# A change to a kernel

A Trainium2 kernel in raw Bass. Each change is traced through the code before it is run; then its result is given, and at the end why.

## The inputs

From the reference program:

~~~python
D_MODEL = 1024
BATCH = 1
SEQ = 512
DEPTH = 2
CHUNK = 64
N_META = 16
N_MIXERS = 2
D_FF = 4 * D_MODEL
EPS = 1e-6
M_HEADS = 8
M_DQK = D_MODEL // (2 * M_HEADS)
M_DV = D_MODEL // M_HEADS
M_QK = M_HEADS * M_DQK
M_V = M_HEADS * M_DV
M_IN = 2 * M_QK + 2 * M_V + 2 * M_HEADS
M_CHUNK = 64
A_HEADS = 8
A_DH = D_MODEL // (2 * A_HEADS)
A_DV = 2 * A_DH
Q_BLOCK = 128
SUBLN_EPS = 1e-5
N_MLSTM = (DEPTH + 1) // 2
N_DIFF = DEPTH // 2
kernel_name = "hybrid_mlstm_diffattn_stream_encoder"
_drawn_inputs = setup_inputs
def setup_inputs(seed: int = 0) -> dict:
    key = jax.random.key(seed)
    ks = jax.random.split(key, 16)
    nrm = jax.random.normal
    f32 = jnp.float32
    x = nrm(ks[0], (BATCH, SEQ, D_MODEL), f32)
    meta_tokens = nrm(ks[1], (N_META, D_MODEL), f32)
    norm_gains = 1.0 + 0.02 * nrm(ks[2], (DEPTH, 2, D_MODEL), f32)
    mlstm_w_in = nrm(ks[3], (N_MLSTM, D_MODEL, M_IN), f32) * D_MODEL ** -0.5
    ig_bias = 0.1 * nrm(ks[4], (N_MLSTM, M_HEADS), f32)
    fg_bias = jnp.linspace(3.0, 6.0, M_HEADS, dtype=f32)[None, :] + 0.1 * nrm(ks[5], (N_MLSTM, M_HEADS), f32)
    mlstm_b_gate = jnp.concatenate([ig_bias, fg_bias], axis=-1)
    mlstm_head_gain = 1.0 + 0.02 * nrm(ks[6], (N_MLSTM, M_V), f32)
    mlstm_w_out = nrm(ks[7], (N_MLSTM, M_V, D_MODEL), f32) * M_V ** -0.5
    diff_w_in = nrm(ks[8], (N_DIFF, D_MODEL, 3 * D_MODEL), f32) * D_MODEL ** -0.5
    diff_lambda = 0.1 * nrm(ks[9], (N_DIFF, 4, A_DH), f32)
    diff_head_gain = 1.0 + 0.02 * nrm(ks[10], (N_DIFF, A_HEADS * A_DV), f32)
    diff_w_out = nrm(ks[11], (N_DIFF, A_HEADS * A_DV, D_MODEL), f32) * (A_HEADS * A_DV) ** -0.5
    mlp_w_up = nrm(ks[12], (DEPTH, D_MODEL, D_FF), f32) * D_MODEL ** -0.5
    mlp_w_down = nrm(ks[13], (DEPTH, D_FF, D_MODEL), f32) * D_FF ** -0.5
    final_gain = 1.0 + 0.02 * nrm(ks[14], (D_MODEL,), f32)
    return {"x": x, "meta_tokens": meta_tokens, "norm_gains": norm_gains,
            "mlstm_w_in": mlstm_w_in, "mlstm_b_gate": mlstm_b_gate,
            "mlstm_head_gain": mlstm_head_gain, "mlstm_w_out": mlstm_w_out,
            "diff_w_in": diff_w_in, "diff_lambda": diff_lambda,
            "diff_head_gain": diff_head_gain, "diff_w_out": diff_w_out,
            "mlp_w_up": mlp_w_up, "mlp_w_down": mlp_w_down, "final_gain": final_gain}
def setup_inputs(seed=0):
    import zlib
    import numpy as np
    out = dict(_drawn_inputs(seed))
    spreads = {}
    factors = {'mlstm_head_gain': 5.08, 'diff_lambda': 8.0, 'diff_head_gain': 7.245, 'final_gain': 2.853}
    for name, (base, spread) in spreads.items():
        noise = np.random.default_rng([zlib.crc32(name.encode()), seed]).standard_normal(out[name].shape)
        drawn = base * np.exp(spread * noise) if base else spread * noise
        out[name] = __import__('jax').numpy.asarray(drawn.astype(out[name].dtype))
    for name, factor in factors.items():
        out[name] = (out[name] * factor).astype(out[name].dtype)
    return out
~~~

## The kernel

This version passes the check below. Parts that the changes do not touch are left out, as marked.

~~~python
from contextlib import ExitStack
import math
import concourse.bass as bass
from concourse import mybir
ALU = mybir.AluOpType
ACT = mybir.ActivationFunctionType
AX = mybir.AxisListType
F32 = mybir.dt.float32
F32R = mybir.dt.float32r
BF16 = mybir.dt.bfloat16
ds = bass.ds
P = 128
D = 1024
NMETA = 16
X = 512
T = NMETA + X
HALF = T // 2
CB = D // P
FF = 4096
GROUPS = FF // D
HEADS = 8
DQK = 64
GATE_COL = 3072
# ... lines 24 to 32 left out
AHEAD = 2
MISSED = [(7, 6), (14, 12)]
CAME = [(0, 0, 0), (9, 9, 8)]
U_IN0, U_OUT0, U_MLP0 = 0, 24, 32
U_IN1, U_OUT1, U_MLP1 = 96, 120, 128
U_END = 192
ALL = [(0, HALF), (HALF, HALF)]
SEQ = [(NMETA, X)]
B_SUM = 6
# ... lines 42 to 53 left out
B_Q1 = 3
TILES0 = [(0, 128), (128, 128), (256, 128), (384, 128), (512, 16)]
TILES1 = [(16, 128), (144, 128), (272, 128), (400, 128), (0, 16)]
def wait(eng, sem, value):
    if not isinstance(value, int) or value > 0:
        eng.wait_ge(sem, value)
# ... lines 60 to 68 left out
def exists(h):
    return not isinstance(h, int) or 0 <= h < HEADS
def program(nc, a, out):
    with ExitStack() as ctx:
        cursor = [(nc.sbuf_base + 63) // 64 * 64]
        limit = nc.sbuf_usable_end
        def place(name, shape, dt, where, end):
            size = 2 if dt == BF16 else 4
            for n in shape[1:]:
                size *= n
            size = (size + 31) // 32 * 32
            assert where[0] + size <= end, (name, where[0] + size - end)
            t = nc.alloc_sbuf_tensor_at(name, shape, dt, offset=where[0])
            where[0] += size
            return t
        def new(name, shape, dt=F32):
            return place(name, shape, dt, cursor, limit)
        h = new("h", [P, CB, T])
        y_at = cursor[0]
        yh = new("yh", [P, CB, T], F32R)
        yl = new("yl", [P, CB, T], F32R)
        y_end = a_at = cursor[0]
        ah = new("ah", [P, CB, T], F32R)
        al = new("al", [P, CB, T], F32R)
        a_end = cursor[0]
# ... lines 94 to 96 left out
        tbuf = new("tbuf", [P, T])
        abuf = new("abuf", [P, T])
        acc = new("acc", [P, T])
        rb = new("rb", [P, T])
        ident = new("ident", [P, P])
        ones = new("ones", [P, P])
        causal = new("causal", [P, P])
        head_mean = new("head_mean", [P, P])
        gains = new("gains", [P, 48])
        gain_rows = new("gain_rows", [48, P])
        eps_d = new("eps_d", [P, 1])
        eps_s = new("eps_s", [P, 1])
        bias_i = new("bias_i", [HEADS, 1])
        bias_f = new("bias_f", [64, 1])
        stat = new("stat", [P, 2, 8])
        lam = new("lam", [P, 8])
# ... lines 113 to 118 stand in the diff
        meta_in = place("meta_in", [NMETA, D], F32, w0, limit)
        w0 = [arena]
        qkf, vf0, nf = (place(n, [P, T], F32, w0, limit) for n in ("qkf", "vf0", "nf"))
# ... lines 122 to 127 left out
        gx, gabs, gexp, gln, glf, gone = (place(n, [64, T], F32, w0, a_end)
                                          for n in ("gx", "gabs", "gexp", "gln", "glf", "gone"))
        gi, gb, gu, gm, gnm = (place(n, [HEADS, T], F32, w0, a_end) for n in ("gi", "gb", "gu", "gm", "gnm"))
        graw = place("graw", [P, CB, 16], F32, w0, a_end)
        gwh = place("gwh", [P, CB, 40], F32R, w0, a_end)
        gwl = place("gwl", [P, CB, 40], F32R, w0, a_end)
# ... lines 134 to 136 left out
        vf1 = place("vf1", [P, T], F32, w0, limit)
# ... lines 138 to 140 left out
        vth1 = [place(f"vth1{par}", [P, 5, P], F32, w0, limit) for par in range(2)]
        att = place("att", [P, 4, X], F32, w0, limit)
        att_meta = place("att_meta", [NMETA, X], F32, w0, limit)
        attn = place("attn", [P, 4, T], F32, w0, limit)
# ... lines 145 to 151 stand in the diff
        sqf = place("sqf", [P, D], F32, w0, limit)
        ps = ctx.enter_context(nc.psum_tensor("ps", [P, 8, 512], F32))
        gate_rows = nc.dram_tensor("gate_rows", [2 * HEADS, T], F32).ap()
        def sem(name):
            return ctx.enter_context(nc.semaphore(name))
        def sems(names):
            return [sem(n) for n in names.split()]
# ... lines 159 to 168 stand in the diff
        relu_done, sqa_done, ah_done, a_ready = sems("relu_done sqa_done ah_done a_ready")
        gate_mm, gate_dve, gate_act, u_t, ucol_rd = sems("gate_mm gate_dve gate_act u_t ucol_rd")
        stack_hi, stack_lo, v_t, vth_rd, dpre, dexp, dready, emn_done = sems(
            "stack_hi stack_lo v_t vth_rd dpre dexp dready emn_done")
        s_done, p_ready, pv_done, den_done, num_rd, den_sq, x_rd, ssq_done, t_rd = sems(
# ... lines 174 to 179 stand in the diff
            "qhi_done qlo_done khi_done klo_done v_t1 vt_rd1 meta_t meta_rd")
        pv_done1, pv_rd1, ssq_done1, hln_done1, rs_rd1, z_mul1, zh_rd1 = sems(
            "pv_done1 pv_rd1 ssq_done1 hln_done1 rs_rd1 z_mul1 zh_rd1")
        sc_done = [sem(f"sc_done{c}") for c in range(2)]
        max_done = [sem(f"max_done{c}") for c in range(2)]
# ... lines 185 to 188 left out
        w_in0, w_in1 = a["mlstm_w_in"][0], a["diff_w_in"][0]
        w_out0, w_out1 = a["mlstm_w_out"][0], a["diff_w_out"][0]
        def columns(w, c0, n):
            return w.rearrange("(k p) m -> p k m", p=P)[:, :, ds(c0, n)]
        def halves(t):
            return t.rearrange("p (s n) -> p s n", s=2)
        def banks(u, spans):
            b = 2 * (u % 2)
            return ps[:, b:b + 2, 0:HALF] if len(spans) == 2 else ps[:, u % 4, 0:X]
        def tokens(t, spans):
            return halves(t) if len(spans) == 2 else t[:, NMETA:T]
# ... lines 200 to 214 stand in the diff
                sp.dma_start(raw[:, slot, :, :], src).then_inc(raw_in[slot], 16)
            def load_unit(slot, src, split):
                sp.wait_ge(split_lo, split)
                sp.dma_start(raw[:, slot // 2, :, P * (slot % 2):P * (slot % 2) + P], src).then_inc(unit_in[slot], 16)
            def load_halves(w, c0, c1):
                sp.dma_start(raw[:, 0, :, 0:DQK], columns(w, c0, DQK)).then_inc(unit_in[0], 16)
                sp.dma_start(raw[:, 0, :, DQK:P], columns(w, c1, DQK)).then_inc(half_in, 16)
            def head0(h, split):
# ... lines 223 to 228 stand in the diff
                        sp.dma_start(raw[:, j // 2, :, P * (j % 2):P * (j % 2) + P],
                                     columns(w_in0, h * P + D * j, P)).then_inc(unit_in[j], 16)
            def out_weights(w, base):
                if base == U_OUT0:
                    sp.wait_ge(split_lo, base - 2)
# ... lines 234 to 240 left out
            def mlp(layer, base):
                up = a["mlp_w_up"][layer]
                down = a["mlp_w_down"][layer].rearrange("(g k p) m -> g p k m", k=CB, p=P)
                with sp.Fori(0, GROUPS) as g:
                    for j in range(4):
                        load(j % 2, columns(up, g * D + 256 * j, 256), g * 16 + (base + 2 * j - 2))
                    for j in range(4):
                        src = down[ds(g, 1), :, :, 256 * j:256 * j + 256].rearrange("g p k m -> p (g k) m")
                        load(j % 2, src, g * 16 + (base + 8 + 2 * j - 2))
# ... lines 250 to 258 left out
            mlp(1, U_MLP1)
            for i in range(4):
                sp.wait_ge(fmul, i + 1)
                sp.dma_start(out[0, P * i:P * (i + 1), :], fin[:, i, :]).then_inc(out_sent, 16)
# ... lines 263 to 284 stand in the diff
            pool.wait_ge(gate_sent, 32)
            def step0(hd, par, pair):
# ... lines 287 to 292 left out
                pool.dma_start(nmbc[1 - par][:, :],
                               gate_rows[ds(n1 + HEADS, 1), :].broadcast_to([P, T])).then_inc(nrow_in[1 - par], 16)
                pool.wait_ge(dexp, n1 + 1)
                for c0, w in DIAG:
                    blk = dmat[1 - par][0:w, c0:c0 + w]
# ... lines 298 to 305 stand in the diff
        def _(act):
            def copy(o, i, scale=1.0):
                return nc.scalar.activation(o, i, ACT.Copy, scale=scale)
            def split(u, k, layer):
                if isinstance(u, int) and u >= U_END:
                    return
                if k % 2 == 0:
                    missed = 16 * MISSED[layer][k // 2]
                    act.wait_ge(raw_in[k // 2], (u - k) * 4 + (16 - missed))
                wait(act, unit_done, u - RING + 1)
                copy(wh[:, k, :, :], raw[:, k // 2, :, P * (k % 2):P * (k % 2) + P]).then_inc(split_hi, 1)
            def split_unit(u, j, layer, head):
                act.wait_ge(unit_in[j], head * 16 + (CAME[layer][j] + 1) * 16)
                if layer == 0 and j == 0:
                    act.wait_ge(half_in, head * 16 + 16)
                wait(act, unit_done, u - 2)
                copy(wh[:, j, :, :], raw[:, j // 2, :, P * (j % 2):P * (j % 2) + P]).then_inc(split_hi, 1)
# ... lines 323 to 348 stand in the diff
            nc.scalar.activation(gabs[fg, :], gx[fg, :], ACT.Abs).then_inc(gate_act, 1)
            act.wait_ge(gate_act, 1)
            nc.scalar.activation(gexp[fg, :], gabs[fg, :], ACT.Exp, scale=-1.0).then_inc(gate_act, 1)
            act.wait_ge(gate_act, 2)
            nc.scalar.activation(gln[fg, :], gexp[fg, :], ACT.Ln, bias=1.0).then_inc(gate_act, 1)
# ... lines 354 to 358 left out
            def step0(hd, par, pair):
                n1, nxt = hd + 1, exists(hd + 1)
                first = isinstance(hd, int) and hd < 0
# ... lines 362 to 425 left out
            def up_units(layer, base, g_all, spans, factor=None):
                t0 = spans[0][0]
# ... lines 428 to 434 left out
            def mlp(layer, base, spans):
# ... lines 436 to 445 left out
                for k in range(8):
                    if layer == 0 and k >= 8 - AHEAD:
                        split_unit(U_IN1 + k + AHEAD - 8, k + AHEAD - 8, 1, 0)
                    else:
                        split(last + 8 + k + AHEAD, (k + AHEAD) % 4, layer)
                    if layer == 0:
# ... lines 452 to 461 stand in the diff
                    wait(act, attn_rd, n - 1)
                w = NMETA + P * (i + 1)
                b = B_SC[c]
                src = ps[:, b, 0:w] if i < 3 else ps[:, b:b + 2, 0:HALF]
# ... lines 466 to 475 left out
            def keys_hi(par, c):
                k = kf1[64 * c:64 * c + 64, :]
                copy(khs[1 - par][c][0:64, :], k)
                copy(khs[1 - par][c][64:128, :], k).then_inc(khi_done, 1)
            def step1(hd, par, pair):
                n1 = hd + 1
                if exists(hd - 1):
                    turned(hd - 1, hd * 4 - 1, 3)
# ... lines 484 to 498 stand in the diff
                if exists(hd):
                    for c in range(2):
# ... lines 501 to 554 left out
        def _(dve):
            V = nc.vector
            def split(u, k):
                if isinstance(u, int) and u >= U_END:
                    return
                dve.wait_ge(split_hi, u + 1)
                V.tensor_tensor(wl[:, k, :, :], raw[:, k // 2, :, P * (k % 2):P * (k % 2) + P],
                                wh[:, k, :, :].bitcast(F32), ALU.subtract).then_inc(split_lo, 1)
            def norm_prep(n, b, spans):
                t0 = spans[0][0]
                dve.wait_ge(yh_done, 8 * n + b + 1)
                V.scalar_tensor_tensor(yl[:, b, t0:T], h[:, b, t0:T], gains[:, 8 * n + b:8 * n + b + 1],
                                       yh[:, b, t0:T].bitcast(F32), ALU.mult, ALU.subtract).then_inc(y_ready, 1)
                dve.wait_ge(sq_done, 8 * n + b + 1)
                if b == 0:
                    V.tensor_copy(acc[:, t0:T], abuf[:, t0:T]).then_inc(acc_done, 1)
                else:
                    dve.wait_ge(acc_done, 8 * n + b)
                    V.tensor_tensor(acc[:, t0:T], acc[:, t0:T], abuf[:, t0:T], ALU.add).then_inc(acc_done, 1)
            def scaled(u, k, spans, dest, src=None):
# ... lines 575 to 582 stand in the diff
            dve.wait_ge(gwh_done, 1)
# ... lines 584 to 602 stand in the diff
            V.tensor_scalar(gx[fg, :], gx[fg, :], bias_f[fg, 0:1], None, ALU.add).then_inc(gate_dve, 1)
            dve.wait_ge(gate_act, 3)
            V.scalar_tensor_tensor(glf[ig, :], gx[fg, :], 0.0, gln[fg, :], ALU.min, ALU.subtract).then_inc(gate_dve, 1)
            dve.wait_ge(gate_dve, 5)
            V.tensor_tensor_scan(gb[:, :], gone[ig, :], glf[ig, :], 0.0, ALU.mult, ALU.add).then_inc(gate_dve, 1)
            dve.wait_ge(gate_dve, 6)
            V.tensor_tensor(gu[:, :], gi[:, :], gb[:, :], ALU.subtract).then_inc(gate_dve, 1)
            dve.wait_ge(gate_dve, 7)
            V.tensor_tensor_scan(gm[:, :], gu[:, :], gu[:, :], 0.0, ALU.max, ALU.max).then_inc(gate_dve, 1)
            dve.wait_ge(gate_dve, 8)
            V.tensor_tensor(gnm[:, :], gb[:, :], gm[:, :], ALU.add).then_inc(gate_dve, 1)
            dve.wait_ge(gate_dve, 9)
# ... lines 615 to 625 left out
            def step0(hd, par, pair):
                n1, nxt = hd + 1, exists(hd + 1)
                first = isinstance(hd, int) and hd < 0
# ... lines 629 to 682 left out
            def residual(u, k, b, spans, ready=None, src=None):
                dve.wait_ge(unit_done, u + 1)
                ins = V.tensor_tensor(tokens(h[:, b, :], spans), src or banks(k, spans), tokens(h[:, b, :], spans), ALU.add)
                ins.then_inc(evac, 1)
                if ready is not None:
                    dve.wait_ge(evac, u + 1)
# ... lines 689 to 695 stand in the diff
            def up_units(base, spans, g_all, factor=None):
                t0 = spans[0][0]
                for k in range(8):
                    split(base + (k + AHEAD), (k + AHEAD) % 4)
# ... lines 700 to 712 left out
            def mlp(layer, base, spans):
                g0 = 4 * layer
                up_units(base, spans, g0, factor=2 * layer + 1)
                down_units(base + 8, spans)
                with dve.Fori(1, GROUPS - 1) as g:
                    up_units(g * 16 + base, spans, g + g0)
                    down_units(g * 16 + (base + 8), spans)
                last = base + 16 * (GROUPS - 1)
                up_units(last, spans, g0 + GROUPS - 1)
                for k in range(8):
                    split(last + 8 + k + AHEAD, (k + AHEAD) % 4)
                    residual(last + 8 + k, k, k, spans, ready=layer)
# ... lines 725 to 732 stand in the diff
            dve.wait_ge(lam_dve, 1)
            V.tensor_reduce(lam[:, 0:2], lamv[:, :, :].rearrange("p (a b) d -> p a b d", b=2)[:, :, 0, :], AX.X, ALU.add).then_inc(lam_dve, 1)
            dve.wait_ge(lam_act, 1)
# ... lines 736 to 741 stand in the diff
                    w = NMETA + P * (i + 1)
                    if i < 3:
                        V.tensor_reduce(stat[:, i % 2, c:c + 1], ps[:, B_SC[c], 0:w], AX.X, ALU.max,
# ... lines 745 to 764 left out
            def keys_lo(n1, par, c):
                dve.wait_ge(khi_done, n1 * 2 + (c + 1))
                for b in (0, 64):
                    last = V.tensor_tensor(kls[1 - par][c][b:b + 64, :], kf1[64 * c:64 * c + 64, :],
                                           khs[1 - par][c][0:64, :].bitcast(F32), ALU.subtract)
                last.then_inc(klo_done, 1)
            def step1(hd, par, pair):
                n1 = hd + 1
# ... lines 773 to 779 stand in the diff
                if exists(hd):
                    maxima(hd * 4 + 1, 1)
# ... lines 782 to 806 left out
                if exists(hd - 1):
                    dve.wait_ge(rs_rd1, hd)
# ... lines 809 to 815 stand in the diff
                    V.tensor_tensor(blk(al, hd - 1)[:, NMETA:T], zf[:, :], blk(ah, hd - 1)[:, NMETA:T].bitcast(F32),
                                    ALU.subtract).then_inc(z_ready, 1)
# ... lines 818 to 827 left out
        def _(pe):
            mm = nc.tensor.matmul
            def blocks(u, slot, mh, ml, spans, bank, free, kb0=0, kb1=CB, block_wait=None):
                if kb0 == 0:
                    pe.wait_ge(split_lo, u + 1)
                    wait(pe, evac, free)
                for kb in range(kb0, kb1):
                    if block_wait is not None:
                        block_wait(kb)
                    for n, (w, m) in enumerate(((wh, mh), (wh, ml), (wl, mh))):
                        for s, (t0, w_) in enumerate(spans):
                            last = mm(ps[:, bank + s, 0:w_], w[:, slot, kb, :], m[:, kb, t0:t0 + w_],
                                      start=(kb == 0 and n == 0), stop=(kb == CB - 1 and n == 2))
                if kb1 == CB:
                    last.then_inc(unit_done, 1)
            def unit(u, k, mh, ml, spans, block_wait=None):
                if len(spans) == 2:
# ... lines 845 to 885 stand in the diff
                    pe.wait_ge(p_ready, HEADS)
                blocks(U_OUT0 + k, k, ah, al, ALL, 2 * k, U_OUT0, kb0, kb1, z_block(0))
# ... lines 888 to 897 left out
            def step0(hd, par, pair):
                n1, nxt = hd + 1, exists(hd + 1)
                first = isinstance(hd, int) and hd < 0
                if exists(hd):
                    pe.wait_ge(stack_lo, hd + 1)
                    wait(pe, p_ready, hd)
                    if isinstance(hd, int) and hd == 0:
                        pe.wait_ge(evac, 3)
                    for j, t0, t1, b, c in PIECES:
                        s0, rows = TILES0[j]
                        for m, q in enumerate((qhs[par], qls[par])):
# ... lines 909 to 925 stand in the diff
                    pe.wait_ge(num_rd, hd + 1)
                    weighted(par, None, den_done)
                if nxt:
# ... lines 929 to 946 left out
                if nxt:
                    pe.wait_ge(evac, n1 * 3 + 2)
                    wait(pe, t_rd, n1)
                    for s, (t0, w) in enumerate(TILES0):
# ... lines 951 to 965 stand in the diff
                    for k in range(8):
                        unit(u0 + k, k, yh, yl, spans, y_block(2 * layer + 1) if first and k == 0 else None)
                        if first and k == 0:
                            mean_squares(2 * layer + 1, spans)
                    for k in range(8):
                        unit(u0 + (8 + k), k, ah, al, spans,
                             (lambda kb: pe.wait_ge(a_ready, g * 8 + (kb + 1))) if k == 0 else None)
                group(base, g0, True)
                with pe.Fori(1, GROUPS) as g:
                    group(g * 16 + base, g + g0)
# ... lines 976 to 985 stand in the diff
                for c in range(2):
                    wait(pe, exp_done[c], n)
# ... lines 988 to 1015 left out
            def squares(n):
                pe.wait_ge(pv_rd1, n + 1)
                mm(ps[:, B_PV1, :], head_mean[:, :], abuf[:, NMETA:T], start=True, stop=True).then_inc(ssq_done1, 1)
            def out_part(k, kb0, kb1):
                if kb0 == 0 and k == 2:
                    pe.wait_ge(exp_done[0], 4 * HEADS)
                blocks(U_OUT1 + k, k, ah, al, SEQ, k, U_OUT1, kb0, kb1, z_block(1))
            def step1(hd, par, pair):
                n1, nxt = hd + 1, exists(hd + 1)
                last_head = isinstance(hd, int) and hd == HEADS - 1
# ... lines 1026 to 1031 stand in the diff
                if exists(hd - 1):
                    turn(hd * 4 - 1, 3)
                if nxt:
# ... lines 1035 to 1063 left out
                if exists(hd):
# ... lines 1065 to 1067 left out
                        out_part(0, 5, 6)
                        out_part(1, 0, 1)
                    wait(pe, meta_rd, hd)
# ... lines 1071 to 1094 stand in the diff
                elif last_head:
                    out_part(1, 5, 6)
            heads_loop(pe, 1, step1)
# ... lines 1098 to 1129 left out
~~~

## The check

Each version is built for the chip and then run in the instruction-level simulator with its race detector on. The run must end, and the outputs must be finite and agree with the reference within bounds. A version can fail by a data race, a semaphore race, a deadlock, NaN or inf, wrong values, a read of memory that it has not written, or a refusal by the build. The simulator fills memory that was never written with NaN and refuses most reads of bytes that still belong to an earlier tile. The race detector takes semaphore waits and drains, with what follows from them, as order. Queue order serves between TensorE's matmuls and transposes, except in the row-tile case below; on another engine it does not order a compute instruction's write after an earlier compute instruction's read, whatever the distance. It also counts as data races, when nothing orders them, two engines on one PSUM bank and 32-partition quadrant, reads included; two matmuls from different row tiles of one tiling mode into one bank and quadrant; and two Pool instructions in which different Q7 cores both read or both write the same 16 partitions, the cores being counted from each operand's start partition. A wait on an engine's compute instruction covers its earlier compute instructions. Most reads of SBUF or PSUM bytes last written under another tensor's name are refused, padding included.

## Change 1, to the kernel above

~~~diff
--- before.py
+++ after.py
@@ -113,6 +113,7 @@
         ucol = new("ucol", [P, 5, HEADS])
         neg_row = new("neg_row", [1, P], BF16)
         one_row = new("one_row", [1, 64], BF16)
+        lamv = new("lamv", [P, 4, DQK])
         arena = cursor[0]
         w0 = [arena]
         xin = place("xin", [P, 4, D], F32, w0, limit)
@@ -145,7 +146,6 @@
         es = [[place("e00", [P, T], F32, w0, limit), place("e01", [P, T], F32, w0, limit)],
               [tbuf, place("e11", [P, T], F32, w0, limit)]]
         zf = place("zf", [P, X], F32, w0, limit)
-        lamv = place("lamv", [P, 4, DQK], F32, [a_at], a_end)
         w0 = [arena]
         fin = place("fin", [P, 4, D], F32, w0, limit)
         gfin = place("gfin", [P, D], F32, w0, limit)
@@ -159,10 +159,10 @@
         raw_in = [sem(f"raw_in{i}") for i in range(RAW)]
         mrow_in = [sem(f"mrow_in{i}") for i in range(2)]
         nrow_in = [sem(f"nrow_in{i}") for i in range(2)]
-        x_in, small_in, lamv_in, gfin_in, gate_sent, out_sent = sems("x_in small_in lamv_in gfin_in gate_sent out_sent")
-        consts, ident_made, gain_t, gain_rd, gw_zero, gwh_done, gw_ready = sems(
-            "consts ident_made gain_t gain_rd gw_zero gwh_done gw_ready")
-        x_t, hx_rd, hm_rd = sems("x_t hx_rd hm_rd")
+        small_in, gains_in, meta_come, lamv_in, gfin_in, gate_sent, out_sent = sems("small_in gains_in meta_come lamv_in gfin_in gate_sent out_sent")
+        ones_made, consts, ident_made, gain_t, gain_rd, gw_zero, gwh_done, gw_ready = sems(
+            "ones_made consts ident_made gain_t gain_rd gw_zero gwh_done gw_ready")
+        x_t, hx_rd, meta_t0, hm_rd = sems("x_t hx_rd meta_t0 hm_rd")
         split_hi, split_lo, unit_done, evac = sems("split_hi split_lo unit_done evac")
         h_ready, yh_done, y_ready, sq_done, acc_done, sum_done, ln_done, rb_ready = sems(
             "h_ready yh_done y_ready sq_done acc_done sum_done ln_done rb_ready")
@@ -174,6 +174,7 @@
             "s_done p_ready pv_done den_done num_rd den_sq x_rd ssq_done t_rd")
         lsig, w_done, hln_done, e_done, rs_rd, z_mul, zh_rd, z_ready = sems(
             "lsig w_done hln_done e_done rs_rd z_mul zh_rd z_ready")
+        x_in = [sem(f"x_in{i}") for i in range(4)]
         unit_in = [sem(f"unit_in{i}") for i in range(3)]
         half_in = sem("half_in")
         qhi_done, qlo_done, khi_done, klo_done, v_t1, vt_rd1, meta_t, meta_rd = sems(
@@ -200,15 +201,15 @@
         block = ctx.enter_context(nc.Block())
         @block.sync
         def _(sp):
-            sp.dma_start(xin[:, :, :], a["x"][0].rearrange("(i p) d -> p i d", p=P)).then_inc(x_in, 16)
-            sp.dma_start(meta_in[:, :], a["meta_tokens"]).then_inc(x_in, 16)
-            sp.dma_start(gain_rows[0:32, :], a["norm_gains"].rearrange("l n (c p) -> (l n c) p", p=P)).then_inc(small_in, 16)
-            sp.dma_start(gain_rows[32:40, :], a["mlstm_head_gain"].rearrange("l (c p) -> (l c) p", p=P)).then_inc(small_in, 16)
-            sp.dma_start(gain_rows[40:48, :], a["diff_head_gain"].rearrange("l (c p) -> (l c) p", p=P)).then_inc(small_in, 16)
+            def load_x(j):
+                sp.dma_start(xin[:, :, 256 * j:256 * j + 256],
+                             a["x"][0].rearrange("(i p) d -> p i d", p=P)[:, :, 256 * j:256 * j + 256]).then_inc(x_in[j], 16)
+            load_x(0)
+            sp.dma_start(graw[:, :, :], columns(w_in0, GATE_COL, 16)).then_inc(small_in, 16)
             bg = a["mlstm_b_gate"].rearrange("l (g o) -> (l g) o", o=1)
             sp.dma_start(bias_i[:, :], bg[0:HEADS, :]).then_inc(small_in, 16)
             sp.dma_start(bias_f[FG_ROW:FG_ROW + HEADS, :], bg[HEADS:2 * HEADS, :]).then_inc(small_in, 16)
-            sp.dma_start(graw[:, :, :], columns(w_in0, GATE_COL, 16)).then_inc(small_in, 16)
+            load_x(1)
             def load(slot, src, split=None):
                 if split is not None:
                     sp.wait_ge(split_lo, split)
@@ -223,6 +224,8 @@
                 for j in range(3):
                     if split is not None:
                         sp.wait_ge(split_lo, split + j)
+                    elif j > 0:
+                        load_x(j + 1)
                     if j == 0:
                         load_halves(w_in0, h * DQK, h * DQK + D // 2)
                     else:
@@ -263,22 +266,28 @@
             sp.wait_ge(out_sent, 4 * 16)
         @block.gpsimd
         def _(pool):
-            nc.gpsimd.memset(ones[:, :], 1.0).then_inc(consts, 1)
-            nc.gpsimd.memset(head_mean[:, :], 1.0 / P).then_inc(consts, 1)
+            nc.gpsimd.memset(ones[:, :], 1.0).then_inc(ones_made, 1)
+            pool.wait_ge(ones_made, 1)
+            nc.gpsimd.affine_select(out=ident[:, :], in_=ones[:, :], compare_op=ALU.is_equal, fill=0.0, base=0,
+                                    pattern=[[-1, P]], channel_multiplier=1).then_inc(ident_made, 1)
+            nc.gpsimd.memset(gwh[:, :, :].bitcast(F32), 0.0).then_inc(gw_zero, 1)
+            nc.gpsimd.memset(gwl[:, :, :].bitcast(F32), 0.0).then_inc(gw_zero, 1)
             nc.gpsimd.memset(eps_d[:, :], EPS).then_inc(consts, 1)
             nc.gpsimd.memset(eps_s[:, :], SUBLN_EPS).then_inc(consts, 1)
+            nc.gpsimd.memset(head_mean[:, :], 1.0 / P).then_inc(consts, 1)
             nc.gpsimd.memset(one_row[:, :], 1.0).then_inc(consts, 1)
             nc.gpsimd.memset(neg_row[:, 0:64], NEG).then_inc(consts, 1)
             nc.gpsimd.memset(neg_row[:, 64:P], 0.0).then_inc(consts, 1)
+            nc.gpsimd.affine_select(out=causal[:, :], in_=ones[:, :], compare_op=ALU.is_ge, fill=0.0, base=0,
+                                    pattern=[[1, P]], channel_multiplier=-1).then_inc(consts, 1)
+            for c in range(1, CB):
+                pool.wait_ge(sq_done, c + 1)
+                wait(pool, acc_done, c if c > 1 else 0)
+                nc.gpsimd.tensor_tensor(acc[:, :], abuf[:, :] if c == 1 else acc[:, :], (abuf, tbuf)[c % 2][:, :],
+                                        ALU.add).then_inc(acc_done, 2 if c == 1 else 1)
             nc.gpsimd.memset(gone[:, :], 1.0).then_inc(consts, 1)
-            nc.gpsimd.memset(gwh[:, :, :].bitcast(F32), 0.0).then_inc(gw_zero, 1)
-            nc.gpsimd.memset(gwl[:, :, :].bitcast(F32), 0.0).then_inc(gw_zero, 1)
+            pool.dma_start(lamv[:, :, :], a["diff_lambda"][0:1].broadcast_to([P, 4, DQK])).then_inc(lamv_in, 16)
             pool.wait_ge(consts, 8)
-            nc.gpsimd.affine_select(out=ident[:, :], in_=ones[:, :], compare_op=ALU.is_equal, fill=0.0, base=0,
-                                    pattern=[[-1, P]], channel_multiplier=1).then_inc(ident_made, 1)
-            nc.gpsimd.affine_select(out=causal[:, :], in_=ones[:, :], compare_op=ALU.is_ge, fill=0.0, base=0,
-                                    pattern=[[1, P]], channel_multiplier=-1).then_inc(ident_made, 1)
-            pool.wait_ge(ident_made, 2)
             pool.wait_ge(gate_dve, 10)
             pool.dma_start(gate_rows[0:HEADS, :], gm[:, :]).then_inc(gate_sent, 16)
             pool.dma_start(gate_rows[HEADS:2 * HEADS, :], gnm[:, :]).then_inc(gate_sent, 16)
@@ -298,8 +307,6 @@
                     last = nc.gpsimd.tensor_tensor(blk, blk, causal[0:w, 0:w], ALU.mult)
                 last.then_inc(dready, 1)
             heads_loop(pool, 1, step0, tail=0)
-            pool.wait_ge(unit_done, U_IN1)
-            pool.dma_start(lamv[:, :, :], a["diff_lambda"][0:1].broadcast_to([P, 4, DQK])).then_inc(lamv_in, 16)
             pool.wait_ge(z_ready, 2 * HEADS)
             pool.dma_start(gfin[:, :], a["final_gain"].rearrange("(o d) -> o d", o=1).broadcast_to([P, D])).then_inc(gfin_in, 16)
         @block.scalar
@@ -323,26 +330,30 @@
             def norm_prep(n, b, spans):
                 t0 = spans[0][0]
                 copy(yh[:, b, t0:T], h[:, b, t0:T], gains[:, 8 * n + b:8 * n + b + 1]).then_inc(yh_done, 1)
-                wait(act, acc_done, 8 * n + b)
-                nc.scalar.activation(abuf[:, t0:T], h[:, b, t0:T], ACT.Square).then_inc(sq_done, 1)
-            def norm_factor(n, spans):
+                wait(act, acc_done, 8 * n + b if n > 0 else b - 1)
+                sq = tbuf if n == 0 and b % 2 else abuf
+                nc.scalar.activation(sq[:, t0:T], h[:, b, t0:T], ACT.Square).then_inc(sq_done, 1)
+            def norm_factor(n, spans, bank=B_SUM):
                 act.wait_ge(sum_done, n + 1)
-                src = ps[:, B_SUM:B_SUM + 2, 0:HALF] if len(spans) == 2 else ps[:, B_SUM, 0:X]
+                src = ps[:, bank:bank + 2, 0:HALF] if len(spans) == 2 else ps[:, bank, 0:X]
                 nc.scalar.activation(tokens(rb[:, :], spans), src, ACT.Ln, bias=eps_d[:, 0:1], scale=1.0 / D).then_inc(ln_done, 1)
                 act.wait_ge(ln_done, n + 1)
                 nc.scalar.activation(tokens(rb[:, :], spans), tokens(rb[:, :], spans), ACT.Exp, scale=-0.5).then_inc(rb_ready, 1)
             nc.scalar.preload_act_table_set("natural_log_exp_and_others")
-            for u in range(AHEAD):
-                split_unit(u, u, 0, 0)
+            act.dma_start(gain_rows[0:32, :], a["norm_gains"].rearrange("l n (c p) -> (l n c) p", p=P)).then_inc(gains_in, 16)
+            act.dma_start(gain_rows[32:40, :], a["mlstm_head_gain"].rearrange("l (c p) -> (l c) p", p=P)).then_inc(gains_in, 16)
+            act.dma_start(gain_rows[40:48, :], a["diff_head_gain"].rearrange("l (c p) -> (l c) p", p=P)).then_inc(gains_in, 16)
+            act.dma_start(meta_in[:, :], a["meta_tokens"]).then_inc(meta_come, 16)
+            act.wait_ge(meta_t0, 1)
+            copy(h[:, :, 0:NMETA], ps[:, 7, 0:P].rearrange("p (c t) -> p c t", t=NMETA)).then_inc(hm_rd, 1)
+            act.wait_ge(hm_rd, 1)
+            act.wait_ge(gain_rd, 1)
             for c in range(CB):
-                act.wait_ge(x_t, c + 1)
-                copy(h[:, c, 0:NMETA], ps[:, 4 + c % 2, 0:NMETA]).then_inc(hm_rd, 1)
-                if c == 0:
-                    act.wait_ge(gain_rd, 1)
-                act.wait_ge(hm_rd, c + 1)
                 act.wait_ge(hx_rd, c + 1)
                 norm_prep(0, c, ALL)
-            norm_factor(0, ALL)
+                if c in (0, 2):
+                    split_unit(c // 2, c // 2, 0, 0)
+            norm_factor(0, ALL, 4)
             split_unit(2, 2, 0, 0)
             fg = slice(FG_ROW, FG_ROW + HEADS)
             act.wait_ge(gate_dve, 4)
@@ -452,10 +463,11 @@
                         act.wait_ge(h_ready, base_h(2) + k + 1)
                         norm_prep(2, k, ALL)
             out_product(0, U_OUT0, 1, ALL)
-            mlp(0, U_MLP0, ALL)
-            norm_factor(2, ALL)
             act.wait_ge(lam_dve, 2)
             nc.scalar.activation(lam[:, 2:4], lam[:, 0:2], ACT.Exp).then_inc(lam_act, 1)
+            mlp(0, U_MLP0, ALL)
+            split_unit(U_IN1 + 2, 2, 1, 0)
+            norm_factor(2, ALL)
             def scores(n, i, c):
                 act.wait_ge(max_done[c], n + 1)
                 if c == 0:
@@ -484,15 +496,15 @@
                 if exists(hd):
                     scores(hd * 4, 0, 0)
                     scores(hd * 4, 0, 1)
-                if exists(n1):
-                    split_unit(n1 * 3 + (U_IN1 + 2), 2, 1, n1)
-                elif exists(hd):
-                    act.wait_ge(unit_done, U_OUT1)
-                    split(U_OUT1 + 2, 2, 1)
                 if exists(hd):
                     act.wait_ge(v_t1, hd + 1)
                     copy(vth1[par][:, 0:4, :], ps[:, B_TR1, :].rearrange("p (s e) -> p s e", e=P))
                     copy(vth1[par][0:16, 4, :], ps[0:16, B_TR1 + 1, 0:P]).then_inc(vt_rd1, 1)
+                    if exists(n1):
+                        split_unit(n1 * 3 + (U_IN1 + 2), 2, 1, n1)
+                    else:
+                        act.wait_ge(unit_done, U_OUT1)
+                        split(U_OUT1 + 2, 2, 1)
                 if exists(hd - 1):
                     act.wait_ge(meta_t, hd)
                     copy(att_meta[:, :], ps[0:NMETA, B_TR1, :]).then_inc(meta_rd, 1)
@@ -575,8 +587,13 @@
                 dve.wait_ge(unit_done, u + 1)
                 V.tensor_tensor(tokens(dest, spans), src or banks(k, spans), tokens(rb[:, :], spans), ALU.mult).then_inc(evac, 1)
             dve.wait_ge(gain_t, 1)
-            V.tensor_copy(gains[:, :], ps[:, 7, 0:48]).then_inc(gain_rd, 1)
-            dve.wait_ge(small_in, 6 * 16)
+            V.tensor_copy(gains[:, :], ps[:, 6, 0:48]).then_inc(gain_rd, 1)
+            def x_out(c):
+                dve.wait_ge(x_t, c + 1)
+                V.tensor_copy(h[:, c, NMETA:T], ps[:, 4 + c % 2, :]).then_inc(hx_rd, 1)
+            x_out(0)
+            x_out(1)
+            dve.wait_ge(small_in, 3 * 16)
             dve.wait_ge(gw_zero, 2)
             V.tensor_copy(gwh[:, :, 0:HEADS], graw[:, :, 0:HEADS])
             V.tensor_copy(gwh[:, :, FG_ROW:FG_ROW + HEADS], graw[:, :, HEADS:2 * HEADS]).then_inc(gwh_done, 1)
@@ -584,19 +601,20 @@
             V.tensor_tensor(gwl[:, :, 0:HEADS], graw[:, :, 0:HEADS], gwh[:, :, 0:HEADS].bitcast(F32), ALU.subtract)
             V.tensor_tensor(gwl[:, :, FG_ROW:FG_ROW + HEADS], graw[:, :, HEADS:2 * HEADS],
                             gwh[:, :, FG_ROW:FG_ROW + HEADS].bitcast(F32), ALU.subtract).then_inc(gw_ready, 1)
-            for u in range(AHEAD):
-                split(u, u)
             for c in range(CB):
-                dve.wait_ge(x_t, c + 1)
-                V.tensor_copy(h[:, c, NMETA:T], ps[:, c % 4, :]).then_inc(hx_rd, 1)
-                dve.wait_ge(hx_rd, c + 1)
-                norm_prep(0, c, ALL)
+                dve.wait_ge(yh_done, c + 1)
+                V.scalar_tensor_tensor(yl[:, c, :], h[:, c, :], gains[:, c:c + 1], yh[:, c, :].bitcast(F32),
+                                       ALU.mult, ALU.subtract).then_inc(y_ready, 1)
+                if c in (1, 3):
+                    split(c // 2, c // 2)
+                if c + 2 < CB:
+                    x_out(c + 2)
             ig, fg = slice(0, HEADS), slice(FG_ROW, FG_ROW + HEADS)
             split(2, 2)
             dve.wait_ge(rb_ready, 1)
             dve.wait_ge(gate_mm, 1)
-            V.tensor_tensor(halves(gi[:, :]), ps[ig, 4:6, 0:HALF], halves(rb[ig, :]), ALU.mult).then_inc(gate_dve, 1)
-            V.tensor_tensor(halves(gx[fg, :]), ps[fg, 4:6, 0:HALF], halves(rb[fg, :]), ALU.mult).then_inc(gate_dve, 1)
+            V.tensor_tensor(halves(gi[:, :]), ps[ig, 6:8, 0:HALF], halves(rb[ig, :]), ALU.mult).then_inc(gate_dve, 1)
+            V.tensor_tensor(halves(gx[fg, :]), ps[fg, 6:8, 0:HALF], halves(rb[fg, :]), ALU.mult).then_inc(gate_dve, 1)
             dve.wait_ge(gate_dve, 1)
             V.tensor_scalar(gi[:, :], gi[:, :], bias_i[:, 0:1], None, ALU.add).then_inc(gate_dve, 1)
             dve.wait_ge(gate_dve, 2)
@@ -689,7 +707,7 @@
                     V.nop().then_inc(h_ready, 1)
             def out_product(base, n, spans):
                 for k in range(8):
-                    residual(base + k, k, k, spans, ready=n, src=ps[:, 4:6, 0:HALF] if n == 1 and k == 2 else None)
+                    residual(base + k, k, k, spans, ready=n, src=ps[:, 2 * (k % 4):2 * (k % 4) + 2, 0:HALF] if n == 1 else None)
                     if k < 6:
                         split(base + k + 4, k % 4)
                     norm_prep(n, k, spans)
@@ -725,8 +743,6 @@
                     if layer == 0:
                         norm_prep(2, k, ALL)
             out_product(U_OUT0, 1, ALL)
-            mlp(0, U_MLP0, ALL)
-            dve.wait_ge(rb_ready, 3)
             dve.wait_ge(lamv_in, 16)
             V.tensor_tensor(lamv[:, 0, :], lamv[:, 0, :], lamv[:, 1, :], ALU.mult)
             V.tensor_tensor(lamv[:, 2, :], lamv[:, 2, :], lamv[:, 3, :], ALU.mult).then_inc(lam_dve, 1)
@@ -736,6 +752,9 @@
             V.scalar_tensor_tensor(lam[:, 4:5], lam[:, 3:4], -LAMBDA_INIT, lam[:, 2:3], ALU.add, ALU.subtract).then_inc(lam_dve, 1)
             V.tensor_scalar(gains[:, 40:48], gains[:, 40:48], 1.0 - LAMBDA_INIT, None, ALU.mult).then_inc(lam_dve, 1)
             dve.wait_ge(lam_dve, 4)
+            mlp(0, U_MLP0, ALL)
+            split(U_IN1 + 2, 2)
+            dve.wait_ge(rb_ready, 3)
             def maxima(n, i):
                 for c in range(2):
                     dve.wait_ge(sc_done[c], n + 1)
@@ -773,7 +792,7 @@
                 if exists(hd):
                     maxima(hd * 4, 0)
                     weights(hd, hd * 4, 0)
-                if exists(n1):
+                if exists(n1) and exists(hd):
                     split(n1 * 3 + (U_IN1 + 2), 2)
                 elif exists(hd):
                     split(U_OUT1 + 2, 2)
@@ -809,7 +828,8 @@
                     V.tensor_tensor(zf[:, :], zf[:, :], acc[:, NMETA:T], ALU.mult).then_inc(z_mul1, 1)
                 if exists(n1):
                     wait(dve, v_t1, n1)
-                    scaled(n1 * 3 + (U_IN1 + 2), 0, ALL, vf1[:, :])
+                    scaled(n1 * 3 + (U_IN1 + 2), 0, ALL, vf1[:, :],
+                           ps[:, 4:6, 0:HALF] if isinstance(hd, int) and hd < 0 else None)
                     split(n1 * 3 + (U_IN1 + 4), 1)
                 if exists(hd - 1):
                     dve.wait_ge(zh_rd1, hd)
@@ -845,41 +865,19 @@
                     blocks(u, k % 4, mh, ml, spans, 2 * (k % 2), u - 1, block_wait=block_wait)
                 else:
                     blocks(u, k % 4, mh, ml, spans, k % 4, u - 3, block_wait=block_wait)
-            def mean_squares(n, spans):
+            def mean_squares(n, spans, bank=B_SUM):
                 pe.wait_ge(acc_done, 8 * n + 8)
                 for s, (t0, w) in enumerate(spans):
-                    last = mm(ps[:, B_SUM + s, 0:w], ones[:, :], acc[:, t0:t0 + w], start=True, stop=True)
+                    last = mm(ps[:, bank + s, 0:w], ones[:, :], acc[:, t0:t0 + w], start=True, stop=True)
                 last.then_inc(sum_done, 1)
             def y_block(n):
                 return lambda kb: pe.wait_ge(y_ready, 8 * n + kb + 1)
-            pe.wait_ge(ident_made, 1)
-            pe.wait_ge(small_in, 6 * 16)
-            nc.tensor.transpose(ps[:, 7, 0:48], gain_rows[:, :], ident[0:48, 0:48]).then_inc(gain_t, 1)
-            pe.wait_ge(x_in, 2 * 16)
-            for c in range(CB):
-                wait(pe, hx_rd, c - 3)
-                wait(pe, hm_rd, c - 1)
-                for i in range(4):
-                    nc.tensor.transpose(ps[:, c % 4, P * i:P * (i + 1)], xin[:, i, P * c:P * (c + 1)], ident[:, :])
-                nc.tensor.transpose(ps[:, 4 + c % 2, 0:NMETA], meta_in[:, P * c:P * (c + 1)],
-                                    ident[0:NMETA, 0:NMETA]).then_inc(x_t, 1)
-            pe.wait_ge(gw_ready, 1)
-            pe.wait_ge(hm_rd, CB)
-            for kb in range(CB):
-                pe.wait_ge(y_ready, kb + 1)
-                for n, (w, m) in enumerate(((gwh, yh), (gwh, yl), (gwl, yh))):
-                    for s, (t0, w_) in enumerate(ALL):
-                        last = mm(ps[0:40, 4 + s, 0:w_], w[:, kb, :], m[:, kb, t0:t0 + w_],
-                                  start=(kb == 0 and n == 0), stop=(kb == CB - 1 and n == 2))
-            last.then_inc(gate_mm, 1)
-            pe.wait_ge(gain_rd, 1)
-            mean_squares(0, ALL)
             def z_block(layer):
                 return lambda kb: pe.wait_ge(z_ready, HEADS * layer + kb + 1)
             def part0(n1, j, kb0, kb1):
                 first = isinstance(n1, int) and n1 == 0
                 if first and j == 2:
-                    pe.wait_ge(gate_dve, 2)
+                    pe.wait_ge(ln_done, 1)
                 blocks(n1 * 3 + j, j, yh, yl, ALL, 2 * j if first else 0, 0 if first else n1 * 3 + j, kb0, kb1)
             def out_part0(k, kb0, kb1):
                 if kb0 == 0 and k > 0:
@@ -909,17 +907,17 @@
                             last = mm(ps[0:rows, b, c:c + t1 - t0], ks[par][:, s0:s0 + rows], q[:, t0:t1],
                                       start=(m == 0), stop=(m == 1))
                     last.then_inc(s_done, 1)
-                if nxt:
+                if nxt and not first:
                     part0(n1, 0, 0, CB)
-                else:
+                elif not nxt:
                     out_part0(0, 0, 4)
                 if exists(hd):
                     pe.wait_ge(p_ready, hd + 1)
                     pe.wait_ge(vth_rd, hd + 1)
                     weighted(par, vth0[par], pv_done)
-                if nxt:
+                if nxt and not first:
                     part0(n1, 1, 0, CB)
-                else:
+                elif not nxt:
                     out_part0(0, 4, 6)
                     out_part0(1, 0, 3)
                 if exists(hd):
@@ -951,15 +949,51 @@
                         o = ps[:, B_ND, P * s:P * (s + 1)] if w == P else ps[0:w, B_ND + 1, 0:P]
                         last = nc.tensor.transpose(o, vf0[:, t0:t0 + w], ident[:, :])
                     last.then_inc(v_t, 1)
-            pe.wait_ge(hx_rd, CB)
+            def turn_x(c):
+                pe.wait_ge(x_in[c // 2], 16)
+                wait(pe, hx_rd, c - 1)
+                for i in range(4):
+                    last = nc.tensor.transpose(ps[:, 4 + c % 2, P * i:P * (i + 1)], xin[:, i, P * c:P * (c + 1)], ident[:, :])
+                last.then_inc(x_t, 1)
+            pe.wait_ge(ident_made, 1)
+            pe.wait_ge(gains_in, 3 * 16)
+            nc.tensor.transpose(ps[:, 6, 0:48], gain_rows[:, :], ident[0:48, 0:48]).then_inc(gain_t, 1)
+            pe.wait_ge(meta_come, 16)
+            for c in range(CB):
+                last = nc.tensor.transpose(ps[:, 7, NMETA * c:NMETA * (c + 1)], meta_in[:, P * c:P * (c + 1)],
+                                           ident[0:NMETA, 0:NMETA])
+            last.then_inc(meta_t0, 1)
+            turn_x(0)
+            turn_x(1)
+            pe.wait_ge(gw_ready, 1)
+            pe.wait_ge(gain_rd, 1)
+            pe.wait_ge(hm_rd, 1)
+            for kb in range(CB):
+                if kb + 2 < CB:
+                    turn_x(kb + 2)
+                pe.wait_ge(y_ready, kb + 1)
+                for n, (w, m) in enumerate(((gwh, yh), (gwh, yl), (gwl, yh))):
+                    for s, (t0, w_) in enumerate(ALL):
+                        last = mm(ps[0:40, 6 + s, 0:w_], w[:, kb, :], m[:, kb, t0:t0 + w_],
+                                  start=(kb == 0 and n == 0), stop=(kb == CB - 1 and n == 2))
+                if kb == CB - 1:
+                    last.then_inc(gate_mm, 1)
+                if kb >= 1:
+                    part0(0, 0, kb - 1, kb)
+                if kb >= 4:
+                    part0(0, 1, kb - 4, kb - 3)
+            part0(0, 0, 7, CB)
+            mean_squares(0, ALL, 4)
+            part0(0, 1, 4, CB)
             heads_loop(pe, 1, step0, tail=0)
             for k in range(2):
                 out_part0(k, 6, 7)
             out_part0(2, 0, 7)
             for k in range(3):
                 out_part0(k, 7, CB)
+            pe.wait_ge(t_rd, HEADS)
             for k in range(3, 8):
-                unit(U_OUT0 + k, k, ah, al, ALL)
+                blocks(U_OUT0 + k, k % 4, ah, al, ALL, 2 * (k % 4), U_OUT0 + k - 3)
             def mlp(layer, base, spans):
                 g0 = 4 * layer
                 def group(u0, g, first=False):
@@ -976,10 +1010,11 @@
             mlp(0, U_MLP0, ALL)
             def part(n1, j, kb0, kb1, block_wait=None):
                 free = n1 * 3 + (U_IN1 + (-2, 0, 2)[j])
-                if isinstance(n1, int):
-                    free = max(free, U_IN1)
-                blocks(n1 * 3 + (U_IN1 + j), j, yh, yl, SEQ if j == 0 else ALL, B_Q1 if j == 0 else 0,
-                       free, kb0, kb1, block_wait)
+                first = isinstance(n1, int) and n1 == 0
+                if first:
+                    free = U_IN1
+                blocks(n1 * 3 + (U_IN1 + j), j, yh, yl, SEQ if j == 0 else ALL,
+                       B_Q1 if j == 0 else 4 if first and j == 2 else 0, free, kb0, kb1, block_wait)
             def scores(n, i, par):
                 w = NMETA + P * (i + 1)
                 cuts = [(0, w)] if i < 3 else ALL
@@ -1026,6 +1061,8 @@
                 if exists(hd):
                     pe.wait_ge(qlo_done, n1)
                     pe.wait_ge(klo_done, n1 * 2)
+                    if isinstance(hd, int) and hd == 0:
+                        pe.wait_ge(evac, U_IN1 + 3)
                     scores(hd * 4, 0, par)
                 if not exists(hd) and exists(hd - 1):
                     out_part(2, 0, 6)
@@ -1071,24 +1108,26 @@
                     wait(pe, vt_rd1, hd + 1)
                     turn(hd * 4, 0)
                 if nxt:
-                    part(n1, 1, 0, 3)
+                    part(n1, 1, 0, 2)
                 elif last_head:
                     out_part(1, 1, 3)
                 if exists(hd):
                     scores(hd * 4 + 2, 2, par)
                     turn(hd * 4 + 1, 1)
                 if nxt:
-                    part(n1, 1, 3, CB)
+                    part(n1, 1, 2, CB)
                 elif last_head:
                     out_part(1, 3, 5)
                 if exists(hd - 1):
                     if not exists(hd):
                         out_part(3, 3, 6)
-                    squares(hd - 1)
                 if exists(hd):
                     if nxt:
                         pe.wait_ge(evac, n1 * 3 + (U_IN1 + 1))
                     scores(hd * 4 + 3, 3, par)
+                if exists(hd - 1):
+                    squares(hd - 1)
+                if exists(hd):
                     turn(hd * 4 + 2, 2)
                 if nxt:
                     part(n1, 2, 0, CB)
~~~

### Trace

1. Inventory, in the diff's order.
- `lamv` gets its own slot before `arena`: 4*64*4 = 1024 bytes per partition; its place in the `ah` region goes.
- Semaphores: `x_in` becomes four, `small_in` loses the gain loads, and `gains_in`, `meta_come`, `ones_made`, `meta_t0` are new.
- SP: x arrives in four column quarters, interleaved with the first weight units.
- Pool: order of the constants changed, `acc` adds for norm 0 moved here, `gone` memset now after them, `lamv` DMA early.
- ACT: gain and meta DMAs, one meta copy from bank 7, squares alternating `abuf`/`tbuf`, `norm_factor` bank 4, `lam` Exp before `mlp`, V split moved.
- DVE: gains from bank 6, `x_out` on banks 4/5, gate rows from banks 6/7, out-product banks, `lam` work before `mlp`, first layer-1 V from banks 4/5.
- PE: transposes, gate matmuls and `part0(0, 0/1)` interleaved; eight out units over four bank pairs; `part` j=2 in bank 4 for head 0; `squares` moved.

2. Space. `lamv` adds 1024 bytes to `cursor`, which shifts every arena tile. The total includes left-out lines and cannot be formed.

3. Does x arrive in full? `load_x(0)` and `load_x(1)` are called outright; in `head0` with `split` None, j=1 gives `load_x(2)` and j=2 gives `load_x(3)`. `turn_x(c)` waits `x_in[c // 2]` >= 16; c=0 and 1 need columns 0..255, c=7 needs 896..1023. Each semaphore has one DMA. `small_in` carries graw, bias_i and bias_f, which equals the `3 * 16` that DVE waits for.

4. Norm-0 squares. Pool c=1 waits `sq_done` 2, computes `abuf + tbuf` into `acc`, and increments by 2, giving 2. c=2 waits 2, adds `abuf`, giving 3. c=7 waits 7 and leaves 8.
ACT b=2 rewrites `abuf` after `acc_done` 1, met by the add that read square 0. b=3 rewrites `tbuf` after 2, the same add. b=4 waits 3, the add that read square 2. b=7 waits 6, met by c=5, which read the previous `tbuf`. The reuse is ordered, and the end value 8 matches `8 * n + 8` in `mean_squares`.

5. Startup PSUM. Bank 6 holds gains and bank 7 meta; PE waits `gain_rd` and `hm_rd` before the gate matmuls write banks 6 and 7. x alternates banks 4 and 5: `turn_x(2)` waits `hx_rd` 1, the copy of c=0, and `turn_x(7)` waits 6. `mean_squares(0, ALL, 4)` waits `acc_done` 8, which follows `sq_done` 8, before which ACT waited `hx_rd` 8; so banks 4/5 have been read. `part0` j=2 writes bank 4 after `ln_done` 1, after ACT read it. The groups open at once are in banks 0/1, 2/3 and 6/7.

6. Can the startup block? PE kb=1 turns x 3, needing `hx_rd` 2, both of which DVE does early. It then needs `split_lo` 1, made by DVE at c=1 after `split_hi` 1, which ACT makes after c=0. `part0(0, 1)` starts at kb=4 and needs `split_lo` 2, made by DVE at c=3 from ACT's c=2 split. ACT c=2 needs `hx_rd` 3, which DVE issues after c=0. No cycle appears.

7. Constants. The `consts` increments are eps_d, eps_s, head_mean, one_row, two neg_row, causal and gone: eight, so `pool.wait_ge(consts, 8)` can be met. `ident` reads `ones` after `ones_made`. eps_d precedes the Pool adds, and ACT reads it after `sum_done`, which follows `acc_done` 8; a wait on an engine's compute instruction covers its earlier compute instructions. `ident` is covered by `ident_made`.

8. Is `gone` still ordered before its reader? The reader is DVE: `V.tensor_tensor_scan(gb[:, :], gone[ig, :], glf[ig, :], ...)`. Formerly `nc.gpsimd.memset(gone[:, :], 1.0)` stood before the two `gw_zero` memsets, and `dve.wait_ge(gw_zero, 2)` covered it. Now both `gw_zero` memsets come early and `gone` follows the eight-chunk loop of adds, so that wait no longer covers it.

9. Other routes to the scan. DVE's waits before it are `gain_t`, `x_t`, `small_in`, `gw_zero`, `gwh_done`, `yh_done`, `split_hi`, `rb_ready` 1, `gate_mm` 1, `gate_dve` and `gate_act` 3. `rb_ready` comes from `ln_done`, from `sum_done`, from `acc_done` 8, whose last increment is by the c=7 add. The `gone` memset is issued after that add, so nothing waiting on the add covers it.
`gate_act` comes from ACT, whose path from `norm_factor` to `gln` contains no wait on `consts`. PE waits on nothing that Pool raises after c=7 either. The memset's own increment goes to `consts`, and in the printed lines only Pool waits on `consts`. The DVE text from its start to the scan is whole in the listing and diff, so no unseen line can hold that wait.

10. So Pool's write of `gone` rows 0..7 and DVE's read are on two engines with no semaphore path. The Trainium skill's overview page says engines run independently and synchronise only through semaphores. In time the memset probably finishes long before the scan, since `rb_ready`, the gate evacuation and three ACT functions lie between; the bytes would then be 1.0 and the values right. The detector judges order, so lateness does not help.

11. Remaining places, briefly. `lamv` is now written with no earlier user of its bytes, and DVE waits `lamv_in` 16. `lam_dve` 2 and `lam_act` 1 are raised in an order both engines reach: DVE after `out_product`, ACT likewise. The out units k=3..7 use bank pairs 2*(k % 4), free at `U_OUT0 + k - 3`, which for k=4..7 means residual k-4 has been evacuated, the previous user of that pair. The `t_rd` HEADS wait guards bank pair 6/7 for k=3. For layer 1, head 0's V in banks 4/5 is read at `ps[:, 4:6, ...]`, and PE waits `evac` U_IN1+3 before scores.

12. Weighing. Step 8's race holds on every schedule, because no semaphore path exists. No deadlock or wrong count appeared before it, and space cannot be summed but grows only 1 KiB. The forecast is a data race on `gone` between Pool's memset and DVE's scan.

Verdict before the run: it fails with a data race (chance of passing: 7 in 100).

### Result

The version failed with a data race.

~~~text
RaceCondition: Single-core race (core 0)
READ(gone_103) without proper synchronization with prior op WRITE(gone_103) which is Pool instruction #24, but this READ is only synchronized with Pool instructions through #23.
Prior Instruction I-438 :  PL Memset out=[dt.float32@gone_103_set:[[528, 64], [1, 528]]] mode=Const constant=1065353216  update:S[consts]++1
Current Instruction I-1982 : DVE TensorScalarPtr wait:S[gate_dve]>=5 out=[dt.float32@gb_105_set:[[528, 8], [1, 528]]] in=[dt.float32@gone_103_set:[[528, 8], [1, 528]], 0, dt.float32@glf_102_set:[[528, 8], [1, 528]]] op0=AluOpType.mult reverse0=False op1=AluOpType.add reverse1=False apply_transpose=False is_tensor_scalar_addr=False is_scalar_tensor_tensor=True is_tensor_tensor_scan=True negate_second_output=False  update:S[gate_dve]++1
~~~

## Trying a fix

Steps 8 to 10 found it: the write I-438, Pool instruction #24, is the `gone` memset; the read I-1982 is DVE's scan into `gb`. DVE is synchronized with Pool only through #23. A DVE wait on `consts` keeps the adds ahead of the memset.

~~~diff
--- before.py
+++ after.py
@@ -623,4 +623,5 @@
             V.scalar_tensor_tensor(glf[ig, :], gx[fg, :], 0.0, gln[fg, :], ALU.min, ALU.subtract).then_inc(gate_dve, 1)
             dve.wait_ge(gate_dve, 5)
+            dve.wait_ge(consts, 8)
             V.tensor_tensor_scan(gb[:, :], gone[ig, :], glf[ig, :], 0.0, ALU.mult, ALU.add).then_inc(gate_dve, 1)
             dve.wait_ge(gate_dve, 6)
~~~

Eight increments reach `consts`, the last from the `gone` memset, so the new wait covers that write. It cannot close a cycle: Pool's last wait before the memset is for the adds, which DVE has already fed. PE's constants `one_row`, `neg_row` and `head_mean` are written before the add that raises `acc_done` to 8. What remains is a later fault that the first hid, such as an unseen reader of a moved PSUM bank. Chance of passing: 82 in 100.

The patched version passed the check.

The run confirms that the missing order was the only fault the check found; the patched version was not run on a chip. The patch cures the fault: the scan now follows the write. It keeps every move of the change and gives up only the scan's freedom to start before the memset ends, which correctness needs. Setting `gone` before the two `gw_zero` memsets, under `gw_zero` 2, would be another place.

## Why change 1 failed

The rule is the check's: a read on one engine of what another engine wrote needs a semaphore path from that write. Before the change the wait on `gw_zero` supplied it, because `gone` was set ahead of both memsets that raise that semaphore. A second path ran through `ident_made` and `gain_t`, because Pool made `ident` only after `pool.wait_ge(consts, 8)`; the change removed that one too, since `ident` is now made before `gone` is set.

The overview page of the Trainium skill calls unsynchronised concurrent access to one memory a real hazard. Whether the scan could overtake the memset was not run, so harm is unclear.

The trace in hindsight. Steps 8 and 9 decided it: step 8 found that the `gw_zero` wait had lost `gone`, and step 9 followed `rb_ready` back to the c=7 add and found the memset issued after it.

The eight `consts` increments of step 7 are right and are what the repair waits for. The patched version adds only that wait to the failing one, so its pass settles, for the check, the space doubt of step 2 and bears out step 6, which found no cycle. Step 10's claim that the memset probably finishes first is a guess, not run.

To carry over. When a change reorders setup instructions on one engine, list for each moved write the consumer's wait that used to cover it through a later increment, and check that the increment still comes after the write, or that another wait orders the two. Here a memset moved behind the increment that had covered it.
